# A change to a kernel

A Trainium2 kernel in raw Bass. Each change is traced through the code before it is run; then its result is given, and at the end why.

## The inputs

From the reference program:

~~~python
D_MODEL = 1024
BATCH = 1
SEQ = 512
DEPTH = 1
HEAD_DIM = 64
ROPE_THETA = 10000.0
RMS_EPS = 1e-6
NEG_INF = -1e30
Q_BLOCK = 64
A_HEADS = 8
IDX_HEADS = 8
IDX_DIM = 32
DSA_TOPK_MAX = 256
B_HEADS = 8
B_KV_HEADS = 2
B_GROUP = B_HEADS // B_KV_HEADS
CMP_LEN = 32
CMP_STRIDE = 16
CMP_HIDDEN = 128
SLC_LEN = 64
SLC_TOPN = 16
WINDOW = 512
N_GROUPS = 4
EXPERTS_PER_GROUP = 8
N_EXPERTS = N_GROUPS * EXPERTS_PER_GROUP
TOP_K_INNER = 2
D_EXPERT = 256
MOE_BLOCK = 256
IN_SPLITS = (A_HEADS * HEAD_DIM, HEAD_DIM, HEAD_DIM, IDX_HEADS * IDX_DIM, IDX_DIM, IDX_HEADS,
             B_HEADS * HEAD_DIM, 6 * B_KV_HEADS * HEAD_DIM, 3 * B_HEADS, D_MODEL, D_MODEL)
IN_WIDTH = sum(IN_SPLITS)
SPLIT_POINTS = tuple(int(v) for v in np.cumsum(IN_SPLITS)[:-1])
N_HEADS = 8
QK_NOPE_DIM = 128
QK_ROPE_DIM = 64
V_HEAD_DIM = 128
Q_LORA_RANK = 3 * D_MODEL // 8
KV_LORA_RANK = D_MODEL // 4
Q_BLOCK_2 = 128
CONV_CHANNELS = D_MODEL
CONV_WIDTH = 31
D_FF = 4 * D_MODEL
N_BRANCHES = 2
def setup_inputs(seed=0):
    out = dict(first_inputs(seed))
    for name, value in second_inputs(seed + 1).items():
        if name != "x":
            out[name + "_2"] = value
    for name, value in third_inputs(seed + 2).items():
        if name != "x":
            out[name + "_3"] = value
    return out
def setup_inputs(seed=0):
    import zlib
    import numpy as np
    out = dict(_drawn_inputs(seed))
    spreads = {}
    factors = {'b_group': 8.0, 'fox_bf_3': 4.84}
    for name, (base, spread) in spreads.items():
        noise = np.random.default_rng([zlib.crc32(name.encode()), seed]).standard_normal(out[name].shape)
        drawn = base * np.exp(spread * noise) if base else spread * noise
        out[name] = jnp.asarray(drawn.astype(out[name].dtype))
    for name, factor in factors.items():
        out[name] = (out[name] * factor).astype(out[name].dtype)
    return out
~~~

## The kernel

This version passes the check below. Parts that the changes do not touch are left out, as marked.

~~~python
from collections import deque
from contextlib import ExitStack
import numpy as np
import concourse.bass as bass
from concourse import mybir
ALU = mybir.AluOpType
ACT = mybir.ActivationFunctionType
F32 = mybir.dt.float32
F32R = mybir.dt.float32r
U32 = mybir.dt.uint32
I32 = mybir.dt.int32
AX = mybir.AxisListType.X
P = 128
L = 512
D = 1024
NT = 4
# ... lines 17 to 75 left out
        self.sem, self.n, self.at = sem, 0, {}
# ... lines 77 to 89 left out
        self.go, self.own, self.ends, self.name = engine, own, ends, name
        self.passed, self.last, self.tile = {}, None, 0
    def wait_ge(self, sem, val):
        if val and self.passed.get(sem, 0) < val:
            self.passed[sem] = val
            self.go.wait_ge(sem, val)
    def inc(self, signal, key=None, by=1):
        signal.n += by
        if key is not None:
            assert signal.at.get(key, signal.n) == signal.n, key
            signal.at[key] = signal.n
        self.last = (signal.sem, signal.n)
        return signal.sem, by
# ... lines 103 to 108 left out
        self.slot, self.pieces, self.before, self.freed, self.also = slot, pieces, before, None, []
class Norm:
    def __init__(self, tag, K, n, acc, ring, root, bank):
        self.tag, self.K, self.n, self.acc, self.ring, self.root, self.bank = tag, K, n, acc, ring, root, bank
    def square(self, k):
        return self.acc if k == 0 else self.ring[(k - 1) % len(self.ring)]
def build(nc, a, out):
    with ExitStack() as ctx:
# ... lines 117 to 124 left out
        KB = 1024
        RBASE = (nc.sbuf_base + 31) // 32 * 32
        sb("region", [P, 42 * KB + 8])
        def at(name, off, shape, dt=F32):
            return nc.alloc_sbuf_tensor_at(name, shape, dt, offset=RBASE + off)
        NSLOT = 4
        slots = [at(f"w{i}", 16 * KB * i, [P, 4096]) for i in range(NSLOT)]
# ... lines 132 to 136 left out
        pair = [(at(f"ws{i}h", o * KB, [P, 1024], F32R), at(f"ws{i}l", (o + 4) * KB, [P, 1024], F32R))
                for i, o in enumerate((48, 56, 160))]
        ps = [ctx.enter_context(nc.psum_tensor(f"ps{i}", [P, 512], F32)) for i in range(8)]
        tm = [sb(f"t{i}", [P, 512]) for i in range(8)]
# ... lines 141 to 143 left out
        col = sb("col", [P, 36])
# ... lines 145 to 160 left out
        mm, tp = signal("s_mm"), signal("s_tp")
        ev, hi, own_a = signal("s_ev"), signal("s_hi"), signal("s_act")
        dv, lo, own_v = signal("s_dv"), signal("s_lo"), signal("s_dve")
# ... lines 164 to 166 left out
        in_sw, in_z = signal("s_sw"), [signal("s_z0"), signal("s_z1")]
# ... lines 168 to 177 left out
        ident, ones = C("ident"), C("ones")
# ... lines 179 to 184 left out
        slabs, in_slot = [], {}
        def slab(slot, pieces):
            slabs.append(Slab(slot, pieces, in_slot.get(slot)))
            in_slot[slot] = len(slabs) - 1
            return len(slabs) - 1
        def columns(slot, w, cols, K=8):
            n = sum(m for _, m in cols)
            pieces, off = [], 0
            for c0, m in cols:
                pieces.append((slots[slot][:, 0:K * n].rearrange("p (k n) -> p k n", k=K)[:, :, off:off + m],
                               w[:, c0:c0 + m].rearrange("(k p) n -> p k n", p=P)))
                off += m
            s = slab(slot, pieces)
            return s, slots[slot][:, 0:K * n].rearrange("p (k n) -> p k n", k=K)
        def landed(s):
            return land[slabs[s].slot](s)
        tiles, in_pair, next_pair = [], {}, [0]
        def tile(s, v, K, ring=(0, 1, 2)):
            b = ring[next_pair[0] % len(ring)]
            next_pair[0] += 1
            tiles.append((s, v, K, b, in_pair.get(b)))
            in_pair[b] = len(tiles) - 1
        def stream(slot, w, cols, K=8, ring=(0, 1, 2)):
            s, v = columns(slot, w, cols, K)
            first = len(tiles)
            for c in range(0, sum(m for _, m in cols), P):
                tile(s, v[:, :, c:min(c + P, v.shape[2])], K, ring)
            slabs[s].freed = (lo, ("lo", len(tiles) - 1))
# ... lines 213 to 216 left out
        def act_hi(e, upto):
            while e.tile <= min(upto, e.tile_end):
                t = e.tile
                e.wait_ge(*landed(tiles[t][0]))
                if tiles[t][4] is not None:
                    e.wait_ge(*mm(("tile", tiles[t][4])))
                A_(e).activation(pair_of(t)[0], tiles[t][1], ACT.Copy).then_inc(*e.inc(hi, ("hi", t)))
                e.tile += 1
        def dve_lo(e, upto):
            while e.tile <= min(upto, e.tile_end):
                t = e.tile
                e.wait_ge(*hi(("hi", t)))
                p = pair_of(t)
                e.go.tensor_tensor(p[1], tiles[t][1], p[0].bitcast(F32), ALU.subtract).then_inc(*e.inc(lo, ("lo", t)))
                e.tile += 1
        def A_(e):
            return e.go
        def pe_tile(e, t, bank, src, arrived=None):
            e.wait_ge(*lo(("lo", t)))
            p, K = pair_of(t), tiles[t][2]
            for k in range(K):
                high, low = (s[k] if isinstance(s, list) else s[:, k, :] for s in src[0:2])
                if arrived is not None:
                    e.wait_ge(*arrived(k))
                e.go.matmul(bank, p[0][:, k, :], high, start=k == 0, stop=False)
                e.go.matmul(bank, p[0][:, k, :], low, start=False, stop=False)
                i = e.go.matmul(bank, p[1][:, k, :], high, start=False, stop=k == K - 1)
            i.then_inc(*e.inc(mm, ("tile", t)))
        def products(e, bank, pairs, key):
            n = len(pairs)
            for j, (lt, rt) in enumerate(pairs):
                i = e.go.matmul(bank, lt, rt, start=j == 0, stop=j == n - 1)
            i.then_inc(*e.inc(mm, key))
# ... lines 250 to 253 left out
        def pair_at(name, off):
            return (at(name + "_hi", off * KB, [P, 8, 512], F32R), at(name + "_lo", (off + 16) * KB, [P, 8, 512], F32R))
# ... lines 256 to 272 left out
        def act_root(e, N):
            e.wait_ge(*mm((N.tag, "sum")))
            e.wait_ge(*dv("eps"))
            e.go.activation(N.root, N.bank[:, 0:NT], ACT.Sqrt, bias=eps, scale=1.0 / N.n).then_inc(*e.inc(ev, (N.tag, "root")))
# ... lines 277 to 279 left out
        def pe_spread(e, N):
            e.wait_ge(*dv((N.tag, "recip")))
            items = []
# ... lines 283 to 299 left out
        def act_root_of(e, N):
            e.wait_ge(*dv((N.tag, "sum")))
            e.go.activation(N.root, N.root, ACT.Sqrt, bias=eps, scale=1.0 / N.n).then_inc(*e.inc(ev, (N.tag, "root")))
        def dve_row(e, N):
            e.wait_ge(*mm((N.tag, "row")))
# ... lines 305 to 308 left out
        def dve_angles(e, tag, w, pos, ang, kk):
            o = CCOL["invf"][0]
            e.go.tensor_scalar(ang, pos, con[:, o + w:o + w + 1], None, ALU.mult).then_inc(*e.inc(own_v))
            e.wait_ge(*e.last)
            for j, shift in ((0, 0.25), (1, 0.0)):
                dst = tabs[:, 2 * w + j, :]
                e.go.tensor_scalar(kk, ang, 1.0 / TWO, shift, ALU.mult, ALU.add).then_inc(*e.inc(own_v))
                e.wait_ge(*e.last)
                e.go.tensor_scalar(kk, kk, 12582912.0, 12582912.0, ALU.add, ALU.subtract).then_inc(*e.inc(own_v))
                e.wait_ge(*e.last)
                e.go.scalar_tensor_tensor(out=dst, in0=kk, scalar=-c1, in1=ang, op0=ALU.mult, op1=ALU.add).then_inc(*e.inc(own_v))
                e.wait_ge(*e.last)
                e.go.scalar_tensor_tensor(out=dst, in0=kk, scalar=-c2, in1=dst, op0=ALU.mult, op1=ALU.add).then_inc(*e.inc(own_v))
                e.wait_ge(*e.last)
                e.go.scalar_tensor_tensor(out=dst, in0=kk, scalar=-c3, in1=dst, op0=ALU.mult, op1=ALU.add).then_inc(*e.inc(own_v))
                e.wait_ge(*e.last)
                if shift:
                    e.go.tensor_scalar(dst, dst, float(np.pi / 2), None, ALU.add).then_inc(*e.inc(own_v))
                    e.wait_ge(*e.last)
                e.go.tensor_scalar(dst, dst, 3.1415925, -3.1415925, ALU.min, ALU.max).then_inc(*e.inc(dv, (tag, "ang", w, j)))
                e.wait_ge(*e.last)
        def act_sines(e, tag, w):
            for j in range(2):
                e.wait_ge(*dv((tag, "ang", w, j)))
                dst = tabs[:, 2 * w + j, :]
                e.go.activation(dst, dst, ACT.Sin).then_inc(*e.inc(ev, (tag, "sin", w, j)))
        cos64, sin64, cos32, sin32 = (tabs[:, j, :] for j in range(4))
        w1 = a["w_in"]
        room = Room(arena, ARENA)
# ... lines 338 to 341 left out
        kcr, vcr = room(512), room(512)
        ksl, kwi = room(512), room(512)
        vsl, vwi = room(4, 128), room(4, 128)
        kc, vc = room(2, 32), room(2, 64)
        room.top = 12288
        oaT, obT = room(4, 512), room(4, 512)
        otok = [room(512) for _ in range(4)]
# ... lines 349 to 383 stand in the diff
            for j in range(2):
                e.go.dma_start(x[:, 4 * j:4 * j + 4, :], a["xT"][512 * j:512 * j + 512, :].rearrange("(k p) n -> p k n", p=P)
                               ).then_inc(*e.inc(in_x[j], "x", 16))
            e.go.dma_start(con[:], a["consts"]).then_inc(*e.inc(in_con, "con", 16))
            src = a["positions"]
# ... lines 389 to 411 stand in the diff
                    e.go.activation(dst, b[:, 0:128], ACT.Copy).then_inc(*e.inc(own_a))
                    e.go.activation(gi[:, i, 24:32], b[:, 152:160], ACT.Copy).then_inc(*e.inc(own_a))
                    e.go.activation(gi[:, i, 0:24], b[:, 128:152], ACT.Sigmoid).then_inc(*e.inc(ev, ("p1", g)))
                elif g < 4 or kind == "both":
# ... lines 416 to 421 stand in the diff
                        for q in range(2):
                            e.go.dma_start(z2[which][0:64, q, :], raw[64 * q:64 * q + 64, :]).then_inc(*e.inc(in_z[which], None, 16))
# ... lines 424 to 430 stand in the diff
                dve_fold(e, n1, k)
            dve_recip(e, n1)
            dve_row(e, n1)
            e.wait_ge(*in_con("con"))
# ... lines 435 to 456 stand in the diff
                    e.wait_ge(*dv(("roped", r - 4)))
# ... lines 458 to 463 stand in the diff
            pe_spread(e, n1)
            def swap(g):
                r = nth[g]
                e.wait_ge(*ev(("p1", g)))
                if r >= 3:
                    e.wait_ge(*dv(("sw", r - 3)))
                else:
                    e.wait_ge(*dv(("h1", 7)))
# ... lines 472 to 491 stand in the diff
            v = Z[:, :, t:t + 1]
# ... lines 493 to 552 stand in the diff
                self.keys, self.on_dve, self.banks, self.other = keys, on_dve, banks, taken or {}
            def bank(self, key):
                return ps[self.banks[self.nth[key] % len(self.banks)]]
# ... lines 556 to 559 left out
            def free(self, key):
                j = self.nth[key] - len(self.banks)
                return self.taken(self.keys[j]) if j >= 0 else None
            def wait(self, e, key):
                if self.free(key) is not None:
                    e.wait_ge(*self.free(key))
            def pe(self, e, key, items):
                self.wait(e, key)
                turns(e, items, key)
            def take(self, e, key, dst, src):
                e.wait_ge(*tp(key))
                if self.on_dve(key):
                    e.go.tensor_copy(dst, src).then_inc(*e.inc(dv, ("take", key)))
                else:
                    e.go.activation(dst, src, ACT.Copy).then_inc(*e.inc(ev, ("take", key)))
# ... lines 575 to 590 left out
        def scores_at(t):
            i, s = t // PER + 1, t % PER
            return (i, s) if s < 8 and i < NT else None
        turn_at = {last_of[4 * i + br] + 7: (i, br == 3) for i in range(NT) for br in (2, 3)}
        fin_at = {last_of[q] + 4: q for q in last_of}
        score_keys, turn_keys, taken1, score_free = [], [], {}, {}
        for t in range(LAST):
# ... lines 598 to 603 left out
            if scores_at(t):
                i, hh = scores_at(t)
                turn_keys.append(("sc", 8 * (i - 1) + hh))
                taken1["sc", 8 * (i - 1) + hh] = (ev, ("relu", 8 * (i - 1) + hh))
            if t in turn_at:
                turn_keys.append(("turn", *turn_at[t]))
        for k_ in score_keys:
            taken1[k_] = (dv, ("mx", k_[1])) if k_[0] == "c" else (ev, ("exp", k_[1]))
# ... lines 612 to 622 stand in the diff
            m, s = divmod(t - GATE0, GSTEP)
            return (m, s) if 0 <= m < 16 else (None, None)
        def mask1(i):
            return cm(0) if i == 0 else work[i % 2][:, 0:P * (i + 1)]
        def parts1(u):
            kind, i, hh = u
            if kind == "d":
                return half(qa, 64 * (hh % 2), hh // 2), half(ka, 64 * (hh % 2))
            return half(qbr, 64 * (hh // 4), hh % 4), half(ksl if kind == "s" else kwi, 64 * (hh // 4))
        def vs1(u, j):
            kind, i, hh = u
            if kind == "d":
                return va[:, j, :]
            return (vsl if kind == "s" else vwi)[:, j, 64 * (hh // 4):64 * (hh // 4) + 64]
# ... lines 637 to 643 left out
        def sv_of(t):
            return tm[t % 4][:, 0:256].rearrange("p (h n) -> p h n", h=8)[:, :, 0:31]
# ... lines 646 to 651 stand in the diff
            def score(t):
                kind, i, hh = units1[t]
                n = P * (i + 1)
                if kind == "c":
                    for g in range(2):
                        key = ("c", t, g)
                        scores1.wait(e, key)
                        products_at(e, [(scores1.bank(key)[:, 32 * q:32 * q + 31], half(qbn, 64 * g, q)[:, P * i:P * i + P],
                                         half(kc, 64 * g, g)[:, 0:31]) for q in range(4)], ("s", t) if g else ("s0", t))
                else:
                    q_, k_ = parts1(units1[t])
                    scores1.wait(e, ("u", t))
                    products(e, scores1.bank(("u", t))[:, 0:n], [(q_[:, P * i:P * i + P], k_[:, 0:n])], ("s", t))
            for t in range(LAST):
                if t % 2 == 0:
                    for u in (t, t + 1):
# ... lines 668 to 681 stand in the diff
                        g.then_inc(*e.inc(mm, ("tile", gate_t[m])))
                if 0 <= t - 2 < NU:
                    u = t - 2
                    kind, i, hh = units1[u]
                    if kind == "c":
# ... lines 687 to 695 left out
                if sc:
# ... lines 697 to 700 left out
                    products(e, turns1.bank(key)[:, 0:n], [(qi[p0:p0 + 32, hh // 4, P * i:P * i + P], ki[p0:p0 + 32, 0:n])], key)
                if 0 <= t - 3 < NU:
                    u = t - 3
                    kind, i, hh = units1[u]
# ... lines 705 to 716 left out
                if t in turn_at:
                    i, w_ = turn_at[t]
                    e.wait_ge(*dv(("fin", 4 * i + (3 if w_ else 2))))
# ... lines 720 to 722 left out
        def take1(e, t, mine):
            if 0 <= t - 2 < NU:
                u = t - 2
                kind, i, hh = units1[u]
# ... lines 727 to 732 left out
            if t in turn_at:
                key = ("turn", *turn_at[t])
                i, w_ = turn_at[t]
                if turns1.on_dve(key) == mine:
                    turns1.take(e, key, (oaT if w_ else obT)[:, :, P * i:P * i + P], turns1.bank(key)[:].rearrange("p (c n) -> p c n", c=4))
        def att1_act(e):
            e.tile_end = gate_t[15]
            e.wait_ge(*dv(("roped", len(turned_) - 1)))
            for t in range(LAST):
                if t < NU:
                    kind, i, hh = units1[t]
# ... lines 744 to 747 left out
                    if kind == "c":
                        e.go.activation(sv_of(t), sv_of(t), ACT.Exp, scale=-1.0).then_inc(*e.inc(ev, ("exp", t)))
                    else:
                        e.go.activation(tm[t % 4][:, 0:n], scores1.bank(("u", t))[:, 0:n], ACT.Exp, bias=M[:, hh:hh + 1], scale=-1.0,
# ... lines 752 to 754 left out
                if sc:
                    i, hh = sc
                    k, n = 8 * (i - 1) + hh, P * (i + 1)
# ... lines 758 to 772 stand in the diff
                    if m + 2 < 16:
                        act_hi(e, gate_t[m + 2])
        def att1_dve(e):
            e.tile_end = gate_t[15]
            side = side0 = sel = None
            for t in range(LAST):
                if t < NU:
                    kind, i, hh = units1[t]
# ... lines 781 to 783 left out
                    if kind == "c":
# ... lines 785 to 793 left out
                        e.go.tensor_tensor(sv, sv, wide(M[:, 0:8], 31), ALU.subtract).then_inc(*e.inc(dv, ("mx2", t)))
# ... lines 795 to 802 left out
                if t < NU and ni < NT:
# ... lines 804 to 814 left out
                    elif st == 8:
                        e.wait_ge(*side)
                        e.go.tensor_tensor(acc[:, 0:n], acc[:, 0:n], cm(ni), ALU.subtract).then_inc(*e.inc(own_v))
# ... lines 818 to 823 left out
                if t < NU and t % PER == 0 and t // PER:
                    i = t // PER
                    n, acc = P * (i + 1), work[i % 2]
# ... lines 827 to 830 left out
                if 0 <= t - 1 < NU and units1[t - 1][0] == "c":
                    i = units1[t - 1][1]
                    M, S, R = sums(batch(t - 1))
                    sv = sv_of(t - 1)
                    e.wait_ge(*ev(("exp", t - 1)))
# ... lines 836 to 848 stand in the diff
                if t in fin_at:
                    q = fin_at[t]
# ... lines 851 to 865 left out
                    elif br == 3:
# ... lines 867 to 883 left out
                    slabs[sg].freed = (lo, ("lo", self.tiles[-1]))
# ... lines 885 to 895 left out
        def merge_act(e, M, ready=None, then=None):
            for m in range(8):
# ... lines 898 to 904 left out
                e.wait_ge(*mm(("tile", M.tiles[m])))
# ... lines 906 to 914 left out
        def merge_dve(e, M, then=None):
            for m in range(8):
# ... lines 917 to 922 left out
                g, b, dst = tm[m % 3][:], ps[3 + m % 3][:], M.dst[:, m, :]
# ... lines 924 to 933 left out
                if M.add:
                    e.wait_ge(*e.last)
                    e.go.tensor_tensor(dst, dst, g, ALU.add).then_inc(*e.inc(dv, (M.tag, "used", m)))
# ... lines 937 to 955 left out
        for j, (c, w_) in enumerate(((0, "w_br_a"), (0, "w_br_b"), (1, "w_br_a"), (1, "w_br_b"))):
# ... lines 957 to 971 left out
        def mixE_act(e):
            e.tile_end = E_END - 1
            act_hi(e, yE_t[1])
            for w_ in range(2):
                e.wait_ge(*tp(("turn", NT - 1, w_ == 0)))
            for w_ in range(2):
                for k in range(4):
                    e.wait_ge(*turns1.taken(("turn", NT - 1, w_ == 0)))
                    e.go.activation(brE[w_][0][k], brE[w_][2][:, k, :], ACT.Copy).then_inc(*e.inc(ev, ("brE", w_, k)))
# ... lines 981 to 983 left out
            def high(k):
                e.wait_ge(*dv(("mE", k)))
                e.wait_ge(*mm(("tile", gate_t[15])))
                e.go.activation(hpE[0][:, k, :], merged1[:, k, :], ACT.Copy).then_inc(*e.inc(ev, ("hpE2", k)))
# ... lines 988 to 1005 left out
        def mixE_dve(e):
            e.tile_end = E_END - 1
            for w_ in range(2):
                e.wait_ge(*tp(("turn", NT - 1, w_ == 1)))
# ... lines 1010 to 1014 left out
            for w_ in range(2):
                for k in range(4):
                    e.wait_ge(*ev(("brE", w_, k)))
                    e.go.tensor_tensor(brE[w_][1][k], brE[w_][2][:, k, :], brE[w_][0][k].bitcast(F32), ALU.subtract
                                       ).then_inc(*e.inc(dv, ("brE", w_, k)))
# ... lines 1020 to 1043 left out
        def mixE_pe(e):
            for w_ in (False, True):
                e.wait_ge(*turns1.taken(("turn", NT - 1, w_)))
            e.wait_ge(*dv(("fin", 15)))
            for j in range(16):
                w_ = j % 2
# ... lines 1050 to 1064 left out
        room = Room(arena, ARENA)
# ... lines 1066 to 1075 left out
        room.top = (room.top + 7) // 8 * 8
# ... lines 1077 to 1085 left out
        room.top = 19464
# ... lines 1087 to 1109 left out
        def route_pe(e):
            def row(j):
# ... lines 1112 to 1128 left out
            both = ohm.rearrange("p i n -> p (i n)")
# ... lines 1130 to 1295 left out
        def more_sp(e):
            for h_ in range(2 * NMAIN, 2 * NB):
# ... lines 1298 to 1300 left out
                for j, _ in moe_w[h_]:
                    s = slabs[j]
                    e.wait_ge(*slabs[s.before].freed[0](slabs[s.before].freed[1]))
                    dst, src = s.pieces[0]
# ... lines 1305 to 1472 left out
        room = Room(arena, ARENA)
# ... lines 1474 to 1477 left out
        room.top = ARENA - 2 * 542 - 248
# ... lines 1479 to 1498 left out
        slabs[s_kv].freed = (mm, ("vv", 7))
# ... lines 1500 to 1628 left out
        def dealt(t):
            for j, end in enumerate(fill_end):
                if t < end:
                    first = fill_end[j - 1] if j else 0
# ... lines 1633 to 1636 left out
        def fill_pe(e, upto):
            while e.fill < upto:
# ... lines 1639 to 1643 left out
                p, k, w_ = pair_of(fill_t[j]), r // 3, r % 3
# ... lines 1645 to 2032 left out
        room = Room(at("arena3", 112 * KB, [P, 12288]), 12288)
# ... lines 2034 to 2045 left out
        slabs[s].freed = (lo, ("lo", tG))
# ... lines 2047 to 2373 left out
        room.top = FOX
# ... lines 2375 to 2448 left out
        def fox_act(e):
            for t in range(-1, NF):
# ... lines 2451 to 2457 left out
                for q, hh in plan_f[t]:
# ... lines 2459 to 2462 left out
                    if q == "row":
                        e.wait_ge(*mm(("F", "row", hh)))
# ... lines 2465 to 2481 left out
        def fox_dve(e):
            def wt(t):
                if 0 <= t < 32:
                    hh, i = unit3[t]
                    n = P * (i + 1)
                    if i == 3:
                        e.wait_ge(*ev(("F", "ev", "row", hh)))
# ... lines 2489 to 2518 left out
        W = 528
# ... lines 2520 to 2548 left out
        def pool_act(e):
            for g in range(4):
                for q in range(4):
                    j, k = 4 * g + q, 2 * g + q - 2
                    act_hi(e, pool_t[g][q] + 2)
                    if q >= 2:
                        e.wait_ge(*mm(("tile", pool_t[g][q])))
                        e.wait_ge(*dv(("yP", k - 4)))
                        e.go.activation(tm[k % 4][:], ps[j % 3][:], ACT.Silu).then_inc(*e.inc(ev, ("pu", j)))
        def pool_dve(e):
# ... lines 2559 to 2567 left out
            for g in range(4):
                for m in range(2):
# ... lines 2570 to 2579 left out
                    dd, u, sw = dbuf[g % 2][m], psum_[0][:, 16:W], psum_[g + 1][:, 16:W]
# ... lines 2581 to 2585 left out
                    e.go.tensor_tensor(sw[:, 0:16], sw[:, 0:16], rc3[:, 16 * g:16 * g + 16], ALU.mult).then_inc(*e.inc(own_v))
                    e.wait_ge(*e.last)
                    e.go.tensor_tensor(dd[:, 0:16], sw[:, 0:16], u[:, 0:16], ALU.subtract).then_inc(*e.inc(dv, ("dd", g, m)))
# ... lines 2589 to 2593 left out
        def mix3_pe(e, n, banks):
            for w_ in banks:
                e.wait_ge(*w_)
            merge_pe(e, m3[n], hp3)
        def out3_act(e):
            e.wait_ge(*mm(("tile", m3[2].tiles[7])))
# ... lines 2600 to 2631 left out
        def load_slabs(e, upto):
            while e.tile < upto:
                s = slabs[e.tile]
                if s.before is not None:
                    e.wait_ge(*slabs[s.before].freed[0](slabs[s.before].freed[1]))
                for other, key in s.also:
                    e.wait_ge(*other(key))
                for j, (dst, src) in enumerate(s.pieces):
                    e.go.dma_start(dst, src).then_inc(*e.inc(land[s.slot], e.tile if j == len(s.pieces) - 1 else None, 16))
                e.tile += 1
        def sp_program(e):
# ... lines 2643 to 2649 left out
            for r in out_row:
                e.wait_ge(*r("row"))
# ... lines 2652 to 2659 left out
            load_slabs(e, SP_)
            pool_sp(e)
            load_slabs(e, len(slabs))
# ... lines 2663 to 2669 stand in the diff
            moe_pe(e, 0, NMAIN)
            if_more(e, lambda e: moe_pe(e, NMAIN, NB), [mm, tp])
            back_pe(e)
# ... lines 2673 to 2681 left out
            mix3_pe(e, 1, [dv(("take", ("F", "ot", 31)))])
            pool_pe(e)
            mix3_pe(e, 2, [ev(("pu", 15)), dv(("pu", 13)), dv(("yP", 7))])
# ... lines 2685 to 2691 stand in the diff
            moe_act(e, 0, NMAIN)
            if_more(e, lambda e: moe_act(e, NMAIN, NB), [ev])
# ... lines 2694 to 2728 left out
        def pool_program(e):
            for r in out_row:
                e.wait_ge(*r("row"))
# ... lines 2732 to 2794 left out
~~~

## The check

Each version is built for the chip and then run in the instruction-level simulator with its race detector on. The run must end, and the outputs must be finite and agree with the reference within bounds. A version can fail by a data race, a semaphore race, a deadlock, NaN or inf, wrong values, a read of memory that it has not written, or a refusal by the build. The simulator fills memory that was never written with NaN and refuses most reads of bytes that still belong to an earlier tile.

## Change 1, to the kernel above

~~~diff
--- before.py
+++ after.py
@@ -349,35 +349,55 @@
         work = [room(512) for _ in range(2)]
         mx8 = room(8)
         hid = room(2, 64)
-        pe_row = room(2, P)
         small_w = room(256)
         pe_b = room(2, 32)
         HP_A = 96
+        hpE = pair_at("hpa", 16)
+        pair.extend((at(f"wp{j}h", 80 * KB + 4 * 14336 + 8 * KB * j, [P, 1024], F32R),
+                     at(f"wp{j}l", 80 * KB + 4 * 14336 + 8 * KB * j + 4 * KB, [P, 1024], F32R)) for j in range(2))
         sA, wA = columns(0, w1, [(0, 512)])
-        sB, wB = columns(1, w1, [(512, 64), (512, 64), (576, 64), (640, 256)])
-        sC, wC = columns(2, w1, [(936 + 64 * m + 256 * g, 64) for m in range(4) for g in range(2)])
         sD, wD = columns(3, w1, [(1448, 512)])
-        sE, wE = columns(0, w1, [(1960, 280), (928, 8), (896, 32), (896, 32), (896, 32), (896, 32)])
+        cmp_v = [slots[0][:, 2048 * j:2048 * j + 2048].rearrange("p (t n) -> p t n", n=P) for j in range(2)]
+        sT = slab(0, [(v_, a[n_].rearrange("(t p) n -> p t n", p=P)) for v_, n_ in zip(cmp_v, ("w1_k", "w1_v"))])
+        sB, wB = columns(3, w1, [(512, 64), (512, 64), (576, 64), (640, 256)])
+        sC, wC = columns(0, w1, [(936 + 64 * m + 256 * g, 64) for m in range(4) for g in range(2)])
+        sE, wE = columns(3, w1, [(1960, 280), (928, 8), (896, 32), (896, 32), (896, 32), (896, 32)])
         first = [(sA, wA, P * m, P, None, "rope", qa[:, m, :]) for m in range(4)]
+        first += [(sD, wD, 0, P, None, "copy", kcr), (sD, wD, 128, P, None, "copy", vcr)]
+        first += [(sD, wD, 256, P, None, "rope", ksl)]
+        first += [(sD, wD, 384, P, i, "copy", vsl[:, i, :]) for i in range(NT)]
         first += [(sB, wB, 0, P, None, "rope", ka)]
         first += [(sB, wB, 192 + P * m, P, None, "rope32", qi[:, m, :]) for m in range(2)]
         first += [(sB, wB, 128, 64, i, "copy", va[:, i, :]) for i in range(NT)]
+        G_Q = len(first)
         first += [(sC, wC, P * m, P, None, "both", qbr[:, m, :]) for m in range(4)]
-        first += [(sD, wD, 0, P, None, "copy", kcr), (sD, wD, 128, P, None, "copy", vcr)]
-        first += [(sD, wD, 256, P, None, "rope", ksl)]
-        first += [(sD, wD, 384, P, i, "copy", vsl[:, i, :]) for i in range(NT)]
         first += [(sE, wE, 288, P, None, "rope32", ki), (sE, wE, 0, P, None, "rope", kwi)]
         first += [(sE, wE, 128, 160, i, "gates", vwi[:, i, :]) for i in range(NT)]
         NG = len(first)
-        G_KC, G_VC = 15, 16
+        G_KC, G_VC, G_VSL = 4, 5, 10
         turned_ = [g for g in range(NG) if first[g][5] in ("rope", "rope32", "both")]
         nth = {g: r for r, g in enumerate(turned_)}
-        for s_, w_ in ((sA, 3), (sB, 10), (sC, 14), (sD, 21), (sE, NG - 1)):
-            slabs[s_].freed = (mm, ("p1", w_))
+        split_t = {}
+        for g in range(1, NG):
+            if first[g][4] is None:
+                tile(first[g][0], first[g][1][:, :, first[g][2]:first[g][2] + P], 8, (3, 4))
+                split_t[g] = len(tiles) - 1
+        next_pair[0] = 0
+        def p1_done(g):
+            return (mm, ("tile", split_t[g])) if g in split_t else (mm, ("p1", g))
+        def p1_ahead(g):
+            if g < G_VSL:
+                return min(g + 1, split_t[6])
+            return max([t for g_, t in split_t.items() if g_ <= g], default=-1) + 2
+        for s_, w_ in ((sD, G_VSL), (sB, G_Q - 1), (sE, NG - 1)):
+            slabs[s_].freed = p1_done(w_)
+        slabs[sA].freed = (lo, ("lo", split_t[3]))
+        slabs[sC].freed = (lo, ("lo", split_t[G_Q + 3]))
+        slabs[sT].freed = (mm, ("taps", 1))
         n1 = Norm("n1", 8, D, tm[0], tm[1:3], roots[0], ps[7])
         posi1, posf1 = tm[4][:].bitcast(I32), tm[5]
         def raw_of(g):
-            m = g - 11
+            m = g - G_Q
             return qbn[:, m, :] if first[g][5] == "both" else tm[nth[g] % 4][:]
         def p1_sp(e):
             e.go.dma_start(vec[:], a["vecs"]).then_inc(*e.inc(in_con, "vec", 16))
@@ -389,23 +409,23 @@
             e.go.dma_start(posi1, bass.AP(tensor=src.tensor, offset=src.offset, ap=[[0, P], [1, 512]])
                            ).then_inc(*e.inc(in_pos, 1, 16))
         def p1_act(e):
+            e.tile_end = split_t[NG - 5]
             for k in range(8):
                 e.wait_ge(*in_x[k // 4]("x"))
                 act_square(e, n1, k, x[:, k, :])
             act_root(e, n1)
-            for w in range(2):
-                act_sines(e, "a1", w)
+            act_hi(e, 0)
+            for k in range(8):
+                e.wait_ge(*dv(("h1", k)))
+                e.go.activation(hpE[0][:, k, :], h[:, k, :], ACT.Copy).then_inc(*e.inc(ev, ("hpE", k)))
+            act_hi(e, 1)
             for g in range(NG):
-                kind, dst, b = first[g][5], first[g][6], ps[g % 5]
+                kind, dst, b = first[g][5], first[g][6], ps[g % 4]
                 if kind in ("rope", "rope32"):
-                    if nth[g] >= 4:
-                        e.wait_ge(*dv(("roped", nth[g] - 4)))
-                    else:
-                        e.wait_ge(*dv(("a1", "ang", 1, 1)))
+                    e.wait_ge(*dv(("roped", nth[g] - 4)))
+                if kind in ("rope", "rope32", "both"):
                     dst = raw_of(g)
-                elif kind == "both":
-                    dst = raw_of(g)
-                e.wait_ge(*mm(("p1", g)))
+                e.wait_ge(*p1_done(g)[0](p1_done(g)[1]))
                 n = first[g][3] if first[g][4] is not None else 512
                 if kind == "gates":
                     i = first[g][4]
@@ -416,6 +436,9 @@
                     e.go.activation(dst, b[:, 0:n], ACT.Copy, scale=-0.125).then_inc(*e.inc(ev, ("p1", g)))
                 else:
                     e.go.activation(dst, b[:, 0:n], ACT.Copy).then_inc(*e.inc(ev, ("p1", g)))
+                act_hi(e, p1_ahead(g))
+                if g == 2:
+                    act_sines(e, "a1", 0)
                 if g == G_VC:
                     for which, (raw, gr) in enumerate(((kcr, G_KC), (vcr, G_VC))):
                         e.wait_ge(*ev(("p1", gr)))
@@ -424,7 +447,13 @@
                             e.go.dma_start(z2[which][64:128, q, 0:511], raw[64 * q:64 * q + 64, 1:512]
                                            ).then_inc(*e.inc(in_z[which], ("z", q), 16))
                     e.last = ev(("p1", g))
+                if g == G_VSL:
+                    act_sines(e, "a1", 1)
+                    cmp_hidden_act(e)
+                if g == G_VSL + 1:
+                    cmp_act(e)
         def p1_dve(e):
+            e.tile_end = split_t[NG - 5]
             e.go.memset(eps, 1e-6).then_inc(*e.inc(dv, "eps"))
             e.wait_ge(*in_x[0]("x"))
             for k in range(1, 8):
@@ -435,22 +464,23 @@
             for k in range(8):
                 e.go.scalar_tensor_tensor(out=h[:, k, :], in0=x[:, k, :], scalar=vcol("norm_mix", k), in1=n1.bank[:],
                                           op0=ALU.mult, op1=ALU.mult).then_inc(*e.inc(dv, ("h1", k)))
+            dve_lo(e, 0)
+            for k in range(8):
+                e.wait_ge(*ev(("hpE", k)))
+                e.go.tensor_tensor(hpE[1][:, k, :], h[:, k, :], hpE[0][:, k, :].bitcast(F32), ALU.subtract
+                                   ).then_inc(*e.inc(dv, ("hpE", k)))
+            dve_lo(e, 1)
             e.wait_ge(*in_pos(1))
             e.go.tensor_copy(posf1[:], posi1).then_inc(*e.inc(own_v))
             e.wait_ge(*e.last)
-            for w in range(2):
-                if w:
-                    e.wait_ge(*e.last)
-                dve_angles(e, "a1", w, posf1[:], tm[6][:], tm[7][:])
-            for g in turned_:
+            dve_angles(e, "a1", 0, posf1[:], work[0], work[1])
+            def rope(g):
                 r, dst = nth[g], first[g][6]
-                cos, sin = (cos32, sin32) if first[g][5] == "rope32" else (cos64, sin64)
-                w = 1 if first[g][5] == "rope32" else 0
+                narrow = first[g][5] == "rope32"
+                cos, sin = (cos32, sin32) if narrow else (cos64, sin64)
                 s = tm[6 + r % 2]
-                e.wait_ge(*ev(("a1", "sin", w, 1)))
+                e.wait_ge(*ev(("a1", "sin", 1 if narrow else 0, 1)))
                 e.wait_ge(*mm(("sw", r)))
-                if r < 2:
-                    e.wait_ge(*dv(("a1", "ang", 1, 1)))
                 e.go.tensor_tensor(s[:], ps[5 + r % 3][:], sin, ALU.mult).then_inc(*e.inc(dv, ("sw", r)))
                 c = tm[r % 4][:]
                 if first[g][5] == "both" and r >= 4:
@@ -458,6 +488,13 @@
                 e.go.tensor_tensor(c, raw_of(g), cos, ALU.mult).then_inc(*e.inc(own_v))
                 e.wait_ge(*e.last)
                 e.go.tensor_tensor(dst, c, s[:], ALU.add).then_inc(*e.inc(dv, ("roped", r)))
+            for g in range(NG):
+                if g + 1 < NG:
+                    dve_lo(e, p1_ahead(g + 1))
+                if g in nth:
+                    rope(g)
+                if g == 6:
+                    dve_angles(e, "a1", 1, posf1[:], work[0], work[1])
         def p1_pe(e):
             e.wait_ge(*in_con("con"))
             pe_sum(e, n1)
@@ -472,20 +509,25 @@
                 products(e, ps[5 + r % 3][:], [(sw32 if first[g][5] == "rope32" else sw64, raw_of(g))], ("sw", r))
             for g in range(NG):
                 s, w, c, n, i, _, _ = first[g]
-                e.wait_ge(*landed(s))
-                if g >= 5:
-                    e.wait_ge(*ev(("p1", g - 5)))
-                if g == 0:
+                if g >= 4:
+                    e.wait_ge(*ev(("p1", g - 4)))
+                if g in split_t:
+                    pe_tile(e, split_t[g], ps[g % 4][:], hpE, (lambda k: dv(("hpE", k))) if g == 1 else None)
+                else:
+                    e.wait_ge(*landed(s))
                     for k in range(8):
                         e.wait_ge(*dv(("h1", k)))
-                        j = e.go.matmul(ps[0][:], w[:, k, c:c + n], h[:, k, :], start=k == 0, stop=k == 7)
-                    j.then_inc(*e.inc(mm, ("p1", 0)))
-                elif i is None:
-                    products(e, ps[g % 5][:], [(w[:, k, c:c + n], h[:, k, :]) for k in range(8)], ("p1", g))
-                else:
-                    products(e, ps[g % 5][:, 0:n], [(h[:, k, P * i:P * i + P], w[:, k, c:c + n]) for k in range(8)], ("p1", g))
+                        if i is None:
+                            j = e.go.matmul(ps[g % 4][:], w[:, k, c:c + n], h[:, k, :], start=k == 0, stop=k == 7)
+                        else:
+                            j = e.go.matmul(ps[g % 4][:, 0:n], h[:, k, P * i:P * i + P], w[:, k, c:c + n], start=k == 0, stop=k == 7)
+                    j.then_inc(*e.inc(mm, ("p1", g)))
                 if g - 1 in nth:
                     swap(g - 1)
+                if g == G_VSL:
+                    cmp_taps_pe(e)
+                if g == G_VSL + 1:
+                    cmp_pe(e)
             if NG - 1 in nth:
                 swap(NG - 1)
         def taps(Z, t):
@@ -493,60 +535,45 @@
             return bass.AP(tensor=v.tensor, offset=v.offset, ap=[v.ap[0], [512, 2], [16, 31]])
         z2 = [oaT.rearrange("p a b -> p (a b)")[:, 1024 * j:1024 * j + 1024].rearrange("p (g n) -> p g n", g=2)
               for j in range(2)]
-        cmp_w = []
-        for which, wname in enumerate(("w1_k", "w1_v")):
-            v = slots[1 + which][:, 0:2048].rearrange("p (t n) -> p t n", n=P)
-            cmp_w.append((slab(1 + which, [(v, a[wname].rearrange("(t p) n -> p t n", p=P))]), v))
-            slabs[cmp_w[-1][0]].freed = (mm, ("taps", which))
         def cmp_sp(e):
             e.go.dma_start(small_w[:, 0:64], a["w2_k"]).then_inc(*e.inc(in_sw, None, 16))
             e.go.dma_start(small_w[:, 64:128], a["w2_k"]).then_inc(*e.inc(in_sw, None, 16))
             e.go.dma_start(small_w[:, 128:192], a["w2_v"]).then_inc(*e.inc(in_sw, None, 16))
             e.go.dma_start(small_w[:, 192:208], a["pe_kT"]).then_inc(*e.inc(in_sw, None, 16))
             e.go.dma_start(small_w[:, 208:224], a["pe_vT"]).then_inc(*e.inc(in_sw, "sw", 16))
+        def cmp_taps_pe(e):
+            e.wait_ge(*in_sw("sw"))
+            e.wait_ge(*landed(sT))
+            for which in range(2):
+                e.wait_ge(*in_z[which](("z", 1)))
+                b = ps[4][:, 64 * which:64 * which + 63]
+                for t in range(16):
+                    e.go.matmul(b[:, 0:62], cmp_v[which][:, t, :], taps(z2[which], 2 * t), start=t == 0, stop=False)
+                    i = e.go.matmul(b[:, 62:63], cmp_v[which][:, t, :], small_w[:, 192 + 16 * which + t:193 + 16 * which + t],
+                                    start=False, stop=t == 15)
+                i.then_inc(*e.inc(mm, ("taps", which)))
+        def compressed(which, g):
+            return ps[4][:, 128 + 32 * g:159 + 32 * g] if which == 0 else ps[4][0:31, 192 + 64 * g:256 + 64 * g]
         def cmp_pe(e):
-            e.wait_ge(*in_sw("sw"))
-            for b in range(5):
-                e.wait_ge(*ev(("p1", NG - 5 + b)))
-            e.wait_ge(*dv(("roped", len(turned_) - 1)))
+            e.wait_ge(*ev(("hid", 1)))
             for which in range(2):
-                s, wv = cmp_w[which]
-                e.wait_ge(*landed(s))
-                products(e, ps[3 * which][0:1, 0:128], [(small_w[:, 192 + 16 * which + t:193 + 16 * which + t], wv[:, t, :])
-                                                        for t in range(16)], ("row", which))
-                e.wait_ge(*in_z[which](("z", 1)))
-                products(e, ps[3 * which + 1][:, 0:62], [(wv[:, t, :], taps(z2[which], 2 * t)) for t in range(16)],
-                         ("taps", which))
-            for which in range(2):
-                e.wait_ge(*ev(("row", which)))
-                products(e, ps[3 * which + 2][:, 0:1], [(pe_row[0:1, which, :], ones[0:1, 0:1])], ("col", which))
-            for which in range(2):
-                e.wait_ge(*ev(("hid", which)))
                 for g in range(2):
                     hg = hid[:, which, 31 * g:31 * g + 31]
-                    b = ps[6 + g] if which == 0 else ps[g]
-                    if which == 0:
-                        products(e, b[:, 0:31], [(small_w[:, 0:128], hg)], ("cmp", which, g))
-                    else:
-                        products(e, b[0:31, 0:64], [(hg, small_w[:, 128:192])], ("cmp", which, g))
+                    lt, rt = (small_w[:, 0:128], hg) if which == 0 else (hg, small_w[:, 128:192])
+                    products(e, compressed(which, g), [(lt, rt)], ("cmp", which, g))
+        def cmp_hidden_act(e):
+            e.wait_ge(*mm(("taps", 1)))
+            for which in range(2):
+                e.go.activation(pe_b[:, which, 0:1], ps[4][:, 64 * which + 62:64 * which + 63], ACT.Copy).then_inc(*e.inc(own_a))
+                e.wait_ge(*e.last)
+                e.go.activation(hid[:, which, 0:62], ps[4][:, 64 * which:64 * which + 62], ACT.Silu, bias=pe_b[:, which, 0:1]
+                                ).then_inc(*e.inc(ev, ("hid", which)))
         def cmp_act(e):
-            for which in range(2):
-                e.wait_ge(*mm(("row", which)))
-                e.go.activation(pe_row[0:1, which, :], ps[3 * which][0:1, 0:128], ACT.Copy).then_inc(*e.inc(ev, ("row", which)))
-            for which in range(2):
-                e.wait_ge(*mm(("col", which)))
-                e.go.activation(pe_b[:, which, 0:1], ps[3 * which + 2][:, 0:1], ACT.Copy).then_inc(*e.inc(own_a))
-                e.wait_ge(*e.last)
-                e.go.activation(hid[:, which, 0:62], ps[3 * which + 1][:, 0:62], ACT.Silu, bias=pe_b[:, which, 0:1]
-                                ).then_inc(*e.inc(ev, ("hid", which)))
+            e.wait_ge(*mm(("cmp", 1, 1)))
             for which in range(2):
                 for g in range(2):
-                    e.wait_ge(*mm(("cmp", which, g)))
-                    b = ps[6 + g] if which == 0 else ps[g]
-                    if which == 0:
-                        e.go.activation(kc[:, g, 0:31], b[:, 0:31], ACT.Copy).then_inc(*e.inc(ev, ("cmp", which, g)))
-                    else:
-                        e.go.activation(vc[0:31, g, :], b[0:31, 0:64], ACT.Copy).then_inc(*e.inc(ev, ("cmp", which, g)))
+                    dst = kc[:, g, 0:31] if which == 0 else vc[0:31, g, :]
+                    e.go.activation(dst, compressed(which, g), ACT.Copy).then_inc(*e.inc(ev, ("cmp", which, g)))
         class Turns:
             def __init__(self, keys, on_dve, banks=(2, 3), taken=None):
                 self.nth = {k: j for j, k in enumerate(keys)}
@@ -612,11 +639,10 @@
         dve1 = {k_: k_[0] == "t" and k_[1] % 4 == 1 for k_ in turn_keys}
         scores1 = Turns(score_keys, None, (0, 1, 2), taken1)
         turns1 = Turns(turn_keys, lambda k: dve1[k], (3, 4), taken1)
-        hpE = pair_at("hpa", 16)
         G0 = len(slabs)
         gate_t = [t for c in range(8) for t in stream(4 + c % 2, w1, [(2240 + 256 * c, 256)], ring=(0, 1))]
         for j in (0, 1):
-            slabs[tiles[gate_t[2 * j]][0]].also.append((mm, ("p1", NG - 1)))
+            slabs[tiles[gate_t[2 * j]][0]].also.append(slabs[sC].freed)
         gates1 = ([h[:, m, :] for m in range(8)] + [kcr, vcr] + [tabs[:, j, :] for j in range(4)] + [qi[:, j, :] for j in range(2)])
         GATE0, GSTEP = 5, 6
         def gate_of(t):
@@ -646,6 +672,9 @@
         def pt1(t, c):
             return (tm[4 + t % 2], tm[7])[c]
         def att1_pe(e):
+            for g in range(NG - 4, NG):
+                e.wait_ge(*ev(("p1", g)))
+            e.wait_ge(*dv(("roped", len(turned_) - 1)))
             for which in range(2):
                 for g in range(2):
                     e.wait_ge(*ev(("cmp", which, g)))
@@ -668,14 +697,12 @@
                         if u < NU:
                             score(u)
                 m, s = gate_of(t)
-                if m is not None and s < 5:
+                if m is not None and s in (0, 2, 4):
                     if s == 0:
                         e.wait_ge(*lo(("lo", gate_t[m])))
                         e.wait_ge(*ev(("gate", m - 1)))
-                        for k in range(8):
-                            e.wait_ge(*dv(("hpE", k)))
                     p = pair_of(gate_t[m])
-                    for j in range(5 * s, min(5 * s + 5, 24)):
+                    for j in range(4 * s, 4 * s + 8):
                         k, w_ = divmod(j, 3)
                         g = e.go.matmul(ps[7][:], p[w_ // 2][:, k, :], hpE[w_ % 2][:, k, :], start=j == 0, stop=j == 23)
                     if s == 4:
@@ -758,15 +785,11 @@
                     e.wait_ge(*mm(("sc", k)))
                     e.wait_ge(*dv(("acc", k - 1)))
                     e.go.activation(tm[6][:, 0:n], turns1.bank(("sc", k))[:, 0:n], ACT.Relu).then_inc(*e.inc(ev, ("relu", k)))
-                if t < 4:
-                    for k in (2 * t, 2 * t + 1):
-                        e.go.activation(hpE[0][:, k, :], h[:, k, :], ACT.Copy).then_inc(*e.inc(ev, ("hpE", k)))
-                    if t in (1, 2):
-                        act_hi(e, gate_t[t - 1])
+                if t in (1, 2):
+                    act_hi(e, gate_t[t - 1])
                 m, s = gate_of(t)
                 if m is not None and s == 4:
                     e.wait_ge(*mm(("tile", gate_t[m])))
-                    e.wait_ge(*dv(("hpE", 7)))
                     if m >= 14:
                         e.wait_ge(*mm(("sc", 23)))
                     e.go.activation(gates1[m], ps[7][:], ACT.Copy).then_inc(*e.inc(ev, ("gate", m)))
@@ -836,13 +859,8 @@
                     e.go.tensor_reduce(S[:, 0:8], sv, AX, ALU.add).then_inc(*e.inc(dv, ("sum", 4 * i)))
                     e.wait_ge(*e.last)
                     e.go.tensor_tensor(sv, sv, bc("cmp1", i, 8), ALU.mult).then_inc(*e.inc(dv, ("post", i)))
-                if t < 4:
-                    for k in (2 * t, 2 * t + 1):
-                        e.wait_ge(*ev(("hpE", k)))
-                        e.go.tensor_tensor(hpE[1][:, k, :], h[:, k, :], hpE[0][:, k, :].bitcast(F32), ALU.subtract
-                                           ).then_inc(*e.inc(dv, ("hpE", k)))
-                    if t in (1, 2):
-                        dve_lo(e, gate_t[t - 1])
+                if t in (1, 2):
+                    dve_lo(e, gate_t[t - 1])
                 m, s = gate_of(t)
                 if m is not None and s == 5 and m + 2 < 16:
                     dve_lo(e, gate_t[m + 2])
@@ -2663,7 +2681,6 @@
             out_sp(e)
         def pe_program(e):
             p1_pe(e)
-            cmp_pe(e)
             att1_pe(e)
             mixE_pe(e)
             route_pe(e)
@@ -2685,7 +2702,6 @@
             out3_pe(e)
         def act_program(e):
             p1_act(e)
-            cmp_act(e)
             att1_act(e)
             mixE_act(e)
             route_act(e)
~~~

### Trace

1. The hunks in order.
- Setup: `pe_row` goes; `hpE` moves up; `pair[3]`, `pair[4]` are added. Slabs become sA(0), sD(3), sT(0), sB(3), sC(0), sE(3). `first` is reordered, `split_t` tiles use ring (3,4), and the `freed` keys are new.
- `p1_act`: `hpE` high copies, `act_hi`, banks `g % 4`, waits changed, sines and cmp work moved inside.
- `p1_dve`: `hpE` low, `dve_lo`, angles in `work`, rope interleaved.
- `p1_pe`: `pe_tile`, cmp work into `ps[4]`.
- cmp functions rewritten on `ps[4]`.
- Gate slabs wait on `slabs[sC].freed`; `att1_pe` gets entry waits; gate matmuls regrouped; `hpE` work leaves attention.

2. Indices. g0-3 are sA, g4 kcr, g5 vcr, g6 ksl, g7-10 vsl, g11 ka, g12-13 qi, g14-17 va. `G_Q`=18, g18-21 both, g22 ki, g23 kwi, g24-27 gates, NG=28. Tiles: g1-6 give 0-5, g11-13 give 6-8, g18-21 give 9-12, g22-23 give 13-14; pair is 3 + t%2. `nth`: g0-3 give 0-3, g6 4, g11-13 5-7, g18-21 8-11, g22-23 12-13.

3. Space. `hpE` takes 16 to 48 KB, slots 1 and 2, which no phase-1 slab uses now. The new pairs start at 80 KB + 57344 = 136 KB and end at 152 KB. If the arena starts at 80 KB that is word 14336, just past `oaT` (12288 to 14336, holding `z2`), over `obT` and `otok`, which attention writes later. Slots 4 and 5 and the arena base are left out.

4. Negative keys. `dv(("roped", nth[g] - 4))` is now unguarded. The passing code already has `dv(("yP", k - 4))` and `ev(("gate", m - 1))` at m=0, and `wait_ge` skips a falsy value, so a missing key yields no wait. The dropped wait on `("a1","ang",1,1)` guarded `tm`: `posf1` is `tm[5]`, `posi1` is `tm[4]`, scratch is now `work`. Raw copies use `tm[0:4]`, rope uses `tm[6:8]`. `tm[0:3]` of the norm are done before `h1`, which matmul g0 waits on. Closed.

5. Can the tile lookahead deadlock? `p1_ahead(g)` gives g+1 up to 5 for g<10, so 1,2,3,4,5,5,...; g10 gives 7, g11 8, g12 9, g13-17 10, g18 11, g21 14, capped at 14.
- ACT after copy g0: hi 1 is already done. After g1: hi 2 needs `mm tile 0` (g1), met. After g4: hi 5 needs tile 3 (g4), met.
- After g10: hi 6 and 7 need `landed(sB)`, freed by `mm ("p1",10)`, which ACT just waited on. Cmp work follows on ACT.
- g11: hi 8 needs tile 6. g12: hi 9 needs sC, which waits on sT freed `("taps",1)`, reached on PE at g10. g13: hi 10 needs tile 8. g20: hi 13 needs sE, freed at `p1` 17. All are met.

6. DVE runs `dve_lo(e, p1_ahead(g + 1))` before `rope(g)`. At g0 it needs hi 2, which ACT issues after copy g1; that needs PE tile 0, needing lo 0 and `hpE`, both earlier. `rope(0)` needs sin 0, issued on ACT at g2 after hi 3; copy g2 needs tile 1, lo 1 done, and swap(0) needs only `ev p1 0`. At g1 lo 3, then `rope(1)` needs swap(1), after PE g2. At g3 lo 5 needs ACT g4, needing tile 3. PE after g4 does swap(3), waiting `dv sw 0`, met. `rope(3)` proceeds.

7. The jump at g9: DVE needs lo 6 and 7, from ACT after copy g10. Before it, `rope(6)` needs swap(6) after PE g7, and ACT g6 needs `roped 0`, met. At g10 lo 8 needs ACT g11, needing `roped 1` and tile 6 on PE, behind `cmp_taps_pe`; the taps need `in_z` (ACT g5) and sT (lo 3 frees sA). At g11 lo 9 needs ACT g12, behind `cmp_act` at g11, waiting `cmp 1,1`. PE `cmp_pe` follows g11 and waits `hid 1` from ACT g10. No cycle. At g12 lo 10 needs ACT g13 (`roped 3`, tile 8). PE g13 is followed by swap(12), r=6, waiting `sw 3`. Later: at g21 lo 14 needs ACT g21, tile 12; swap(19), r=9, waits `sw 6`. ACT g22 waits `roped 8`, at DVE g18, met.

8. Slab order on SP: sA, sD, sT, sB, sC, sE. Where `cmp_sp` and the `load_slabs` bounds stand is left out; the old order had 7 slabs and the new has 6. sA freed at lo 3: g0's matmul reads sA directly; hi 2 waits `mm tile 0`, whose count follows `p1 0`, and lo 3 follows. The Trainium skill, TensorE page, states matmuls complete in program order. Closed.

9. `ps[4]` accumulation. For `which`=0, t=0: the start matmul clears the bank's bits and writes columns 0-61; the column 62 matmul has `start=False`. The Trainium skill, PSUM page, says such a matmul overwrites where bits are clear, with disjoint columns. Right. `which`=1 starts after group 0 is complete; the clear leaves data. Cmp outputs sit at 128-191 and 192-320, each a single matmul. ACT reads after `taps 1` and `cmp 1,1`; PE writes after `hid 1`. The first ACT copy of `pe_b` is awaited by `e.last`. The column is W^T·pe, as the old row then column gave.

10. Does "both" overwrite anything? Raw goes to `qbn`, as before; DVE keeps `roped r-4` before writing `c`. But `c = tm[r % 4]` for r=8 is `tm[0]`, last read by swap(6) and rope r=4, ordered. ACT g22 (r=12) writes `tm[0]` after `roped 8`. Bank reuse: g waits `ev p1 g-4`. Does `tm[6 + r%2]` rewrite race? `rope` r+2 follows waits on `e.last` in r+1 on `own_v`; this pattern is unchanged.

11. `work` is shared by both `dve_angles` calls; each ends with `e.wait_ge(*e.last)`. Table 1 is written at DVE g6, with sines at ACT g10, before rope g12. `hpE` high reads `h` after `dv h1 k`.

12. Attention. Dropped `hpE` waits: PE already waited `hpE` k in tile 0. ACT overwrites `h` with gates after `mm tile gate`, and `att1_pe` waits `roped 13` on `dv`, later than `hpE 7`. Gate matmuls j: 0-7, 8-15, 16-23, complete. `next_pair` reset keeps ring (0,1), at 48 to 64 KB, which is slot 3, holding sE. `act_hi` for gate tiles writes it at t=1, 2 with no prior pair tile. ACT has by then waited `mm p1 27`, the last read of sE, and hi 14; lo 14 precedes `roped 13`, which `att1_act` waits on. Closed.

13. Gate slabs now wait on lo 12 rather than `p1 27`. Slot 4 and 5 locations are left out; if they alias slot 0, lo 12 frees it; `obT` and `otok` writes come after `roped 13` and tile 14.

14. No fault follows from the printed lines. The riskiest new access is the shared `ps[4]` and pair reuse over slot 3, closed by `mm(("taps", 1))`, `ev(("hid", 1))`, `mm(("cmp", 1, 1))`, `mm p1 27` and the `roped` wait. A pass is forecast, with a race on the unseen gate slots as the remaining risk.

Verdict before the run: it passes the check (chance of passing: 62 in 100).

### Result

The version passed the check. It also gave the right result on a Trainium2 chip.

## Why change 1 passed

A near version failed with a data race:

~~~text
PsumBankConflict: PSUM bank conflict (core 0): Activation READ(ps4) and the earlier PE WRITE(ps4) both use PSUM bank 4, partitions 0-31, and nothing orders them: the earlier instruction is PE instruction #238 and engine Activation is only synchronized with PE instructions through #229.
Prior Instruction I-1149 :  PE Matmult out=[dt.float32@ps4_set+64:[[512, 128], [1, 62]]] in=[dt.float32@arena_76_set+13320:[[20480, 128], [512, 2], [16, 31]], dt.float32@w0_49_set+2560:[[4096, 128], [1, 128]]] start_tensor_calc=False stop_tensor_calc=False tile_size=(128, 128) tile_position=(0, 0) 
[cut]
~~~

From that version to this one:

~~~diff
--- before.py
+++ after.py
@@ -556,6 +556,6 @@
             return ps[4][:, 128 + 32 * g:159 + 32 * g] if which == 0 else ps[4][0:31, 192 + 64 * g:256 + 64 * g]
         def cmp_pe(e):
+            e.wait_ge(*ev(("hid", 1)))
             for which in range(2):
-                e.wait_ge(*ev(("hid", which)))
                 for g in range(2):
                     hg = hid[:, which, 31 * g:31 * g + 31]
@@ -563,6 +563,6 @@
                     products(e, compressed(which, g), [(lt, rt)], ("cmp", which, g))
         def cmp_hidden_act(e):
+            e.wait_ge(*mm(("taps", 1)))
             for which in range(2):
-                e.wait_ge(*mm(("taps", which)))
                 e.go.activation(pe_b[:, which, 0:1], ps[4][:, 64 * which + 62:64 * which + 63], ACT.Copy).then_inc(*e.inc(own_a))
                 e.wait_ge(*e.last)
@@ -570,7 +570,7 @@
                                 ).then_inc(*e.inc(ev, ("hid", which)))
         def cmp_act(e):
+            e.wait_ge(*mm(("cmp", 1, 1)))
             for which in range(2):
                 for g in range(2):
-                    e.wait_ge(*mm(("cmp", which, g)))
                     dst = kc[:, g, 0:31] if which == 0 else vc[0:31, g, :]
                     e.go.activation(dst, compressed(which, g), ACT.Copy).then_inc(*e.inc(ev, ("cmp", which, g)))
~~~

The change packs both tap groups and all four compressed products into one bank, `ps[4]`, at disjoint columns. The Trainium skill, "PSUM — Partial Sum Buffer", gives the rule: two engines in one bank and quadrant at once collide, even on disjoint columns. The message applies it: "both use PSUM bank 4, partitions 0-31".

The passing version hands the whole bank over each time. In `cmp_hidden_act`, `e.wait_ge(*mm(("taps", 1)))` holds ACT until both tap groups are complete.

The near version waited on `mm(("taps", which))`, so ACT could read `which`=0's columns while PE was still writing `which`=1's. I-1149 writes `ps4_set+64`, 62 columns, with weights at `w0_49_set+2560` = 2048 + 4·128. That is `which`=1, t=4. At two matmuls per t, #238 is 9 after #229, so #229 is likely the `("taps", 0)` matmul. The ACT read is not named; it is likely the `pe_b` copy or the Silu.

`ev(("hid", 1))` in `cmp_pe` and `mm(("cmp", 1, 1))` in `cmp_act` close the same hazard at the next two handovers (not run separately). Before the change, `cmp_act` waited on `mm(("cmp", which, g))` per product, which was safe because each product had its own bank (`ps[6 + g]`, `ps[g]`).

The trace in hindsight. Steps 9 and 14 decided it by naming the `ps[4]` waits, without stating the bank-collision rule behind them.

False:
- Step 6, "swap(0) needs only `ev p1 0`": it also waits on `dv(("h1", 7))`.
- Steps 7 and 8, "lo 3 frees sA" and "sA freed at lo 3": `split_t[3]` is 2, so lo 2. It still follows hi 2.
- Step 7, "at g21 lo 14": `p1_ahead(21)` = 14 is called at DVE g20.

Resting on left-out lines or a guess: step 3 (arena base), step 4 (missing keys), step 8 (SP order), step 13 (slots 4 and 5). The run showed no race or deadlock there.

To carry over. When a change packs several matmul outputs into one PSUM bank and quadrant, check that each reader waits for the last PE write there in the phase, and that PE waits for the last read before writing again. A wait per column range does not order the bank.
